# A change to a kernel

A Trainium2 kernel in Tile. Each change is traced through the code before it is run; then its result is given, and at the end why.

## The inputs

From the reference program:

~~~python
D_MODEL = 1024
BATCH = 1
SEQ = 128
DEPTH = 2
DEC_BATCH = 1
DEC_SEQ = 512
PAST_LEN = 128
GRID_W = 64
N_AH_LAYERS = (DEPTH + 1) // 2
N_ML_LAYERS = DEPTH // 2
A_HEADS = 4
A_KV_HEADS = 2
A_GROUP = A_HEADS // A_KV_HEADS
A_HEAD_DIM = 128
A_Q = A_HEADS * A_HEAD_DIM
A_KV = A_KV_HEADS * A_HEAD_DIM
Q_BLOCK = 128
ROPE_THETA = 10000.0
HY_CH = D_MODEL // 2
HY_BANDS = 8
HY_EMB = 1 + 2 * HY_BANDS
HY_W = 64
HY_TARGET = 1e-2
HY_FAST_PCT = 0.3
HY_SLOW_PCT = 1.5
HY_MAX_DECAY = math.log(HY_TARGET) / HY_FAST_PCT
HY_MIN_DECAY = math.log(HY_TARGET) / HY_SLOW_PCT
AH_IN = A_Q + 2 * A_KV + 3 * HY_CH
AH_OUT = A_Q + HY_CH
ML_HEADS = 8
ML_HEAD_DIM = D_MODEL // ML_HEADS
ML_W = ML_HEADS * ML_HEAD_DIM
ML_IN = 4 * ML_W + 4 * ML_HEADS
ML_CHUNK = 64
D_FF = 2816
NORM_EPS = 1e-6
NEG_BIG = -1e30
kernel_name = 'hybrid_diffusion_step'
~~~

The reference program's inputs, by name, type and shape:

~~~text
x_prompt: float32 [1, 128, 1024]
x_sample: float32 [1, 512, 1024]
cache_attn_k: float32 [1, 1, 128, 2, 128]
cache_attn_v: float32 [1, 1, 128, 2, 128]
state_mlstm_C: float32 [1, 1, 2, 8, 128, 128]
state_mlstm_n: float32 [1, 1, 2, 8, 128]
state_mlstm_m: float32 [1, 1, 2, 8]
c: float32 [1, 1024]
c_ctx: float32 [1024]
w_mod: float32 [2, 1024, 6144]
b_mod: float32 [2, 6144]
norm_mix_pre: float32 [2, 1024]
norm_mix_post: float32 [2, 1024]
norm_ffn_pre: float32 [2, 1024]
norm_ffn_post: float32 [2, 1024]
ffn_w_up: float32 [2, 1024, 5632]
ffn_conv_w: float32 [2, 3, 5632]
ffn_conv_b: float32 [2, 5632]
ffn_w_down: float32 [2, 2816, 1024]
ah_w_in: float32 [1, 1024, 2560]
ah_w_out: float32 [1, 1024, 1024]
attn_q_norm: float32 [1, 128]
attn_k_norm: float32 [1, 128]
hy_conv_w: float32 [1, 3, 1536]
hy_conv_b: float32 [1, 1536]
hy_w1: float32 [1, 17, 64]
hy_b1: float32 [1, 64]
hy_w2: float32 [1, 64, 64]
hy_b2: float32 [1, 64]
hy_w3: float32 [1, 64, 1024]
hy_b3: float32 [1, 1024]
hy_sin_freq: float32 [1, 2, 64]
hy_skip: float32 [1, 512]
ml_w_in: float32 [1, 1024, 4128]
ml_b_gates: float32 [1, 32]
ml_conv_w: float32 [1, 3, 2048]
ml_conv_b: float32 [1, 2048]
ml_head_norm: float32 [1, 1024]
ml_w_out: float32 [1, 1024, 1024]
~~~

## The kernel

This version passes the check below. Parts that the changes do not touch are left out, as marked.

~~~python
import math
from contextlib import ExitStack
import numpy as np
import concourse.bass as bass
import concourse.tile as tile
from concourse import mybir
from concourse._compat import with_exitstack
F32 = mybir.dt.float32
FR = mybir.dt.float32r
I32 = mybir.dt.int32
AF = mybir.ActivationFunctionType
ALU = mybir.AluOpType
AX = mybir.AxisListType
P = 128
D = 1024
KT = D // P
LS, LP = 512, 128
# ... lines 18 to 22 left out
HALVES = ((0, 1, 2), (3, 4))
# ... lines 24 to 28 left out
HE = 17
HW = 64
NEG = -1e30
MAGIC = 12582912.0
RSQ = 0x5F3759DF
VEC = {}
_n = 0
for _name, _w in (
    ("g_mix0", 8), ("g_ffn0", 8), ("g_mix1", 8), ("g_ffn1", 8),
    ("fw0", 132), ("fb0", 44), ("fw1", 132), ("fb1", 44),
# ... lines 39 to 45 stand in the diff
NV = _n
def bc(ap, shape):
    return ap.broadcast_to(list(shape))
class Order:
    LAT = 125.0
    def __init__(self):
        self.t = dict.fromkeys(("PE", "DVE", "ACT", "POOL", "SP"), 0.0)
        self.wrote = {}
        self.last = {}
        self.sides = []
        self.ready = set()
        self.cap = {"mm": 3, "aux": 2}
        self.slots = {k: [0.0] * n for k, n in self.cap.items()}
        self.fin = 0.0
        self.cold = 4500.0
        self.after = None
# ... lines 62 to 65 left out
    def blocks(ap):
# ... lines 67 to 69 left out
        for st, n in d[1:]:
            if st > 0:
                hi += st * (n - 1)
            else:
                lo += st * (n - 1)
# ... lines 75 to 83 left out
    def issue(self, eng, cost, outs, ins, lat=0.0):
        t = max(self.t[eng], self.avail(ins) + self.LAT)
        for o in outs + [i for i in ins if str(i.space) == bass.MemoryType.PSUM]:
            x = self.last.get(o.name)
            if x is not None and x[1] != eng:
# ... lines 89 to 102 left out
        for o in list(outs) + list(ins):
            x = self.last.get(o.name)
            if x is None or x[0] < f:
# ... lines 106 to 108 left out
        self.after = self.avail(aps)
    def spawn(self, gen, after=()):
        self.sides.append([max(self.clock, self.avail(after)), gen, ()])
    def when(self, s):
# ... lines 113 to 115 left out
        return s[0] if all(k in self.ready for k in r) else None
    def step(self, s):
# ... lines 118 to 121 left out
        except StopIteration:
            self.sides = [x for x in self.sides if x is not s]
# ... lines 124 to 126 left out
        if self.after is not None:
# ... lines 128 to 130 left out
        elif d is not None:
            s[0] = self.clock + d
        self.fin = keep
    def pump(self):
        while True:
            for s in self.sides:
                w = self.when(s)
                if w is not None and w <= self.clock:
# ... lines 139 to 142 left out
    def first(self):
        return min(((w, n) for n, w in enumerate(map(self.when, self.sides)) if w is not None), default=(None, 0))
    def advance(self):
        w, n = self.first()
        assert w is not None, [(x[1].__name__, x[2]) for x in self.sides]
        self.step(self.sides[n])
    def until(self, t):
        self.pump()
        while True:
            w, n = self.first()
            if w is None or w >= max(t, self.clock):
                return
            self.step(self.sides[n])
    def need(self, keys):
        for k in keys:
            while k not in self.ready:
                self.advance()
    def drain(self):
        while self.sides:
            self.advance()
    def take(self, kind):
        while not self.slots[kind]:
# ... lines 165 to 171 left out
    def gave(self, kind, ap):
        self.slots[kind].append(self.last[ap.name][0])
class Lane:
    def __init__(self, od, engine, key):
        self.od, self.engine, self.key = od, engine, key
# ... lines 177 to 190 left out
    def __getattr__(self, op):
        f = getattr(self.engine, op)
        def call(*args, **kw):
# ... lines 194 to 198 left out
            if op == "dma_start":
# ... lines 200 to 202 left out
                self.od.dma = max(getattr(self.od, "dma", 0.0), self.od.t["SP"], self.od.avail(ins)) + n / 400.0
                f_ = self.od.dma + 2000.0
# ... lines 205 to 217 left out
class Task:
    def __init__(self, run, src=None, prep=None, hold=False, keys=()):
        self.run, self.src, self.prep, self.hold, self.keys = run, src, prep, hold, keys
        self.w = None
class Bunch:
    def __init__(self, nc, od):
        self.tensor = nc.tensor
        self.vector, self.scalar = Lane(od, nc.vector, "DVE"), Lane(od, nc.scalar, "ACT")
        self.gpsimd, self.sync = Lane(od, nc.gpsimd, "POOL"), Lane(od, nc.sync, "SP")
@with_exitstack
def hybrid_step(ctx: ExitStack, tc: tile.TileContext, A: dict, O: dict):
    od = Order()
    nc = Bunch(tc.nc, od)
# ... lines 231 to 236 stand in the diff
    mmp = ctx.enter_context(tc.tile_pool(name="mmp", bufs=3, space=bass.MemoryType.PSUM))
    auxp = ctx.enter_context(tc.tile_pool(name="auxp", bufs=2, space=bass.MemoryType.PSUM))
    def const(shape, name, src=None, dt=F32):
        t = cst.tile(shape, dt, tag=name, name=name)
        if src is not None:
            nc.sync.dma_start(t, src)
        return t
    def page(name, dt=F32):
# ... lines 245 to 252 stand in the diff
        return t
    def aux(name):
        t = auxp.tile([P, 512], F32, tag="aux", name=name)
        od.got("aux", t)
        return t
    def MM(out, lhsT, rhs, start=True, stop=True):
        r = nc.tensor.matmul(out, lhsT, rhs, start=start, stop=stop)
        n = 1
        for d in rhs.shape[1:]:
            n *= d
        t = max(107.0, n / 2.4 + 2.5)
        t = t if rhs.dtype == FR else max(214.0, 4 * n / 2.4 + 5.0)
        od.issue("PE", t, [out], [lhsT, rhs], 100.0)
        LOG.append((r.ins.name, "PE", od.t["PE"]))
    def TR(out, in_, idn=None):
        r = nc.tensor.transpose(out, in_, ident if idn is None else idn)
# ... lines 269 to 272 left out
    ones = const([P, P], "ones")
    nc.vector.memset(ones, 1.0)
    def V(name, i=0, n=1, p0=0, p1=P):
        o = VEC[name][0]
        return vec[p0:p1, o + i : o + i + n]
    def split(h, l, src):
        nc.scalar.copy(h, src)
        nc.vector.tensor_tensor(l, src, h.bitcast(F32), op=ALU.subtract)
    def rsqrt(ss, n, scale, name, eps=EPS):
        v, y, a = small(name + "v", n), small(name + "y", n), small(name + "a", n)
# ... lines 283 to 285 left out
        for _ in range(3):
# ... lines 287 to 291 left out
    def mm3(out, lhs, rhs, first=True, last=True):
        for q, (a, b) in enumerate(SPLIT3):
            MM(out, lhs[a], rhs[b], first and q == 0, last and q == 2)
    PARTS = ((0, CUT, P), (CUT, T, 512))
    def fm_part(ps, w, act, part):
        c0, c1, o = PARTS[part]
        for k in range(KT):
            if k % 2 == 0:
                od.until(od.avail([x[:, k * P : (k + 2) * P] for x in w] + [x[:, c0:c1] for x in act[k] + act[k + 1]]))
            mm3(ps[:, o : o + c1 - c0], [x[:, k * P : (k + 1) * P] for x in w],
                [x[:, c0:c1] for x in act[k]], k == 0, k == KT - 1)
            if k % 2:
                yield
    def fm_task(src, act, name, evac, needs=()):
        def run(w):
            od.need(needs)
            od.take("mm")
            ps = mm(name)
            yield from fm_part(ps, w, act, 0)
            yield from fm_part(ps, w, act, 1)
            evac(ps[:, P : P + T])
            od.gave("mm", ps)
        return Task(run, src)
    def fm_head(specs, act, needs_a, needs_b):
        st = [None] * len(specs)
        def early(n):
            def run(w):
                od.need(needs_a)
                od.take("mm")
                st[n] = (mm(specs[n][1]), w)
                yield from fm_part(st[n][0], w, act, 0)
            return Task(run, specs[n][0], hold=True)
        def late(n):
            def run(_):
                od.need(needs_b)
                ps, w = st[n]
                yield from fm_part(ps, w, act, 1)
                specs[n][2](ps[:, P : P + T])
                od.gave("mm", ps)
                release()
            return Task(run)
        return [early(n) for n in range(len(specs))] + [late(n) for n in range(len(specs))]
    def tm_tasks(lhs, src, nk, tiles, name, finish, prep=None, needs=lambda k: (), single=False):
        pss = {}
        def make(k):
            def run(w):
                od.need(needs(k))
                for i in tiles:
                    if k == 0:
                        od.take("mm")
                        pss[i] = mm(f"{name}_{i}")
                    a = lhs(k, i)
                    od.until(od.avail(list(w) + list(a)))
                    for q, (x, y) in enumerate(SPLIT3):
                        for n in range(2):
                            s = slice(n * 512, n * 512 + 512)
                            MM(pss[i][:, s], a[x], w[y][:, s], k == 0 and q == 0, k == nk - 1 and q == 2)
                    if k == nk - 1 and single:
                        finish(pss[i], i)
                    yield
                if k == nk - 1 and not single:
                    finish(dict(pss), tiles)
            return Task(run, src(k), prep=None if prep is None else (lambda: prep(k)), keys=needs(k))
        return [make(k) for k in range(nk)]
    def conv(ps, wname, bname, m, nm, name):
        z = page(name)
        w = lambda t: V(wname, t * nm + m)
        nc.scalar.activation(z[:, 0:T], ps, AF.Identity, bias=V(bname, m), scale=w(1))
# ... lines 360 to 362 left out
            nc.vector.scalar_tensor_tensor(
                z[:, a : b - 1], ps[:, a + 1 : b], w(2), z[:, a : b - 1], op0=ALU.mult, op1=ALU.add)
        return z
    cs = const([P, KT, 4], "cs", dt=FR)
    sc = const([P, 16], "sc")
    nc.scalar.activation(sc, V("c", 0, 16), AF.Tanh, scale=0.5)
    nc.vector.scalar_tensor_tensor(sc, sc, 1.0, V("c", 0, 16), op0=ALU.add, op1=ALU.mult)
# ... lines 370 to 439 stand in the diff
        n = len(tiles)
        ss = small(name + "ss", n)
        xn = {}
        for j, i in enumerate(tiles):
            xn[i] = row(f"{name}n{i}") if junk is None else junk
            nc.scalar.activation(xn[i], xs[i], AF.Square, accum_out=ss[:, j : j + 1])
            if junk is not None:
                xn[i] = xs[i]
        yield
        r = rsqrt(ss, n, 1.0 / D, name)
        for j, i in enumerate(tiles):
            if j % 2:
                nc.vector.tensor_scalar(xn[i], xs[i], r[:, j : j + 1], None, op0=ALU.mult)
            else:
                nc.scalar.mul(xn[i], xs[i], r[:, j : j + 1])
        yield [("mod", l, s), ("mod", l, s + 1)]
        sh, gs = mods[l, s], mods[l, s + 1]
        for i in tiles:
            g = 0 if i < 4 else 1
            tk = slice(i * P, (i + 1) * P)
            od.side_after(xn[i])
            for b in range(2):
                yield "aux"
                ps = aux(f"{name}t{i}{b}")
# ... lines 464 to 467 left out
                for q in range(4):
                    k = 4 * b + q
                    t = slice(q * P, (q + 1) * P)
                    nc.vector.tensor_scalar(y[:, t], ps[:, t], gs[:, k, g : g + 1], sh[:, k, g : g + 1],
                                            op0=ALU.mult, op1=ALU.add)
                od.gave("aux", ps)
                for q in range(4):
                    k = 4 * b + q
                    split(act[k][0][:, tk], act[k][1][:, tk], y[:, q * P : (q + 1) * P])
                yield 0
            od.ready.add((key, l, i))
    def boundary(pss, tiles, l, s, xs, nxt, name, key):
        n = len(tiles)
        ss = small(name + "ss", n)
        t = {}
        for j, i in enumerate(tiles):
            t[i] = row(f"{name}t{i}")
            nc.scalar.activation(t[i], pss[i], AF.Square, accum_out=ss[:, j : j + 1])
            if xs[i] is None:
                xs[i] = row(f"x{i}")
                nc.sync.dma_start(xs[i], A["x"][i * P : (i + 1) * P, :])
        yield
        r = rsqrt(ss, n, 1.0 / D, name)
        yield [("mod", l, s)]
        for j, i in enumerate(tiles):
            nc.vector.scalar_tensor_tensor(t[i], pss[i], r[:, j : j + 1], mods[l, s, 0 if i < 4 else 1],
                                           op0=ALU.mult, op1=ALU.mult)
            od.gave("mm", pss[i])
        for i in tiles:
            nc.vector.tensor_tensor(xs[i], xs[i], t[i], op=ALU.add)
            if nxt is None:
                nc.sync.dma_start(O["y"][i * P : (i + 1) * P, :], xs[i])
        if nxt is None:
            return
        yield
        yield from pre_norm(xs, tiles, l + (s == 5), 3 if s == 2 else 0, nxt, name + "n", key)
# ... lines 504 to 508 left out
    def sin_arg(ps, fname, bname, name):
        x = page(name + "x")[:HW, :T]
        k = page(name + "k")[:HW, :T]
        nc.vector.tensor_scalar(x, ps, V(bname, 0, 1, 0, HW), V(fname, 0, 1, 0, HW), op0=ALU.add, op1=ALU.mult)
# ... lines 513 to 518 left out
    def block(b):
        if b == 4:
            return slice(LS, T)
        t0 = (b // 2) + 2 * P * (b % 2)
        return slice(t0, t0 + 2 * P - 1, 2)
    hy = {}
    def forward(ft, src_c, src_s, cols, C, S, name):
        n = cols.stop - cols.start
        for comp, src, dst in ((0, src_c, C), (1, src_s, S)):
            yield "mm"
            ps = mm(f"{name}f{comp}")
            for par in range(2):
                for q in range(2):
                    o = (par * 2 + comp) * 256 + ft * P
                    MM(ps[:, par * 512 : par * 512 + n], hy["dft"][q][:, o : o + P],
                       src[par * 2 + q][:, cols], q == 0, q == 1)
            t = page(f"{name}o{comp}")[:, 0:n]
            nc.scalar.copy(t, ps[:, 512 : 512 + n])
# ... lines 537 to 541 left out
            od.gave("mm", ps)
            yield
    def filters():
        z, w, w3 = hy["z"], hy["w"], hy["w3"]
        src, wt = z[:HE], w[:HE, 0:HW]
        for n, (fn, bn) in enumerate((("hf0", "hb1"), ("hf1", "hb2"))):
            yield "mm"
            ps = mm(f"hyp{n}")
            MM(ps[:HW, 0:512], wt, src[:, 0:512])
            MM(ps[:HW, 512:T], wt, src[:, 512:T])
            x = sin_arg(ps[:HW, 0:T], fn, bn, f"hys{n}")
            od.gave("mm", ps)
            h = page(f"hyh{n}")
            nc.scalar.activation(h[:HW, :T], x, AF.Sin)
            src, wt = h[:HW], w[:HW, HW : 2 * HW]
# ... lines 557 to 559 left out
        c = slice(0, HC)
        for b in range(5):
            yield "mm"
            ps = mm(f"hyf{b}")
            for n in range(2):
                MM(ps[:, n * 512 : n * 512 + 512], h[: HW + 1, block(b)], w3[: HW + 1, n * 512 : n * 512 + 512])
# ... lines 566 to 569 left out
            nc.scalar.copy(fb[:, c], ps[:, 512:1024])
            nc.vector.tensor_tensor(s_[:, c], ps[:, 0:512], fb[:, c], op=ALU.add)
            nc.vector.tensor_tensor(d_[:, c], ps[:, 0:512], fb[:, c], op=ALU.subtract)
            od.gave("mm", ps)
# ... lines 574 to 579 left out
        yield act_keys("am", 0, range(NTT))
        G = []
        for ft in range(2):
            gc, gs = row(f"gc{ft}"), row(f"gs{ft}")
            yield from forward(ft, hs, hd, c, gc, gs, f"g{ft}")
            G.append((gc, gs))
        gp = row("gp")
        yield "mm"
        ps = mm("gpp")
        for q, s_ in enumerate((hs[4], hd[4])):
            MM(ps[:, q * 512 : q * 512 + 512], hy["dfp"][:, q * P : (q + 1) * P], s_[:, c])
        nc.scalar.copy(gp, ps)
        od.gave("mm", ps)
        hy["G"], hy["gp"] = G, gp
        od.ready.add("G")
    vx, vt, yv, mix = {}, {}, {}, {}
    def gated_value(i, z1, zv):
# ... lines 597 to 606 left out
        for b in range(5):
            nc.scalar.copy(vt[b][:, i * P : (i + 1) * P], ps[:, b * P : (b + 1) * P])
        od.gave("mm", ps)
        od.ready.add(("vt", i))
    def load_idft():
        hy["dfi"] = [row(f"dfi{q}") for q in range(2)]
# ... lines 613 to 616 left out
    def inverse(i, ab, yp):
        ch = slice(i * P, (i + 1) * P)
        cl = (i % 2) * P
        ps = mm(f"iy{i}")
        for par in range(2):
            for n, (ft, comp) in enumerate(((0, 0), (0, 1), (1, 0), (1, 1))):
                o = (par * 2 + comp) * 256
                MM(ps[:, par * 256 : par * 256 + 256],
                   ab[par * 2 + comp][:, ft * 256 + cl : ft * 256 + cl + P],
                   hy["dfi"][ft][:, o : o + 256], n == 0, n == 3)
        for q in range(2):
            MM(ps[:, 512:T], yp[q][:, ch], hy["dip"][:, q * P : (q + 1) * P], q == 0, q == 1)
        ys = vx[i][:, 0:LS].rearrange("p (t a) -> p t a", a=2)
        nc.vector.scalar_tensor_tensor(ys, ys, V("hskip", i), ps[:, 0:LS].rearrange("p (a t) -> p t a", a=2),
                                       op0=ALU.mult, op1=ALU.add)
        nc.vector.scalar_tensor_tensor(vx[i][:, LS:T], vx[i][:, LS:T], V("hskip", i), ps[:, LS:T],
                                       op0=ALU.mult, op1=ALU.add)
        od.gave("mm", ps)
        od.ready.add(("y", i))
    def long_conv():
        yield ["G"]
        G, gp = hy["G"], hy["gp"]
        yield "mm"
        ps = mm("vpp")
        for q in range(2):
            MM(ps[:, q * 512 : q * 512 + 512], hy["dfp"][:, q * P : (q + 1) * P], vt[4][:, 0:HC])
        vp = row("vpc")
        nc.scalar.copy(vp, ps)
        od.gave("mm", ps)
# ... lines 646 to 653 left out
        for hf in range(2):
            cols = slice(hf * 256, hf * 256 + 256)
            ab = [page(f"ab{hf}{q}")[:, 0:512] for q in range(4)]
            for ft in range(2):
                C, S = page(f"vc{ft}{hf}")[:, 0:512], page(f"vs{ft}{hf}")[:, 0:512]
                yield from forward(ft, vt, vt, cols, C, S, f"v{ft}{hf}")
                two = lambda x: x.rearrange("p (a b) -> p a b", a=2)
                gc, gs = (two(x)[:, :, cols] for x in G[ft])
# ... lines 662 to 668 left out
                a, b = slice(0, 256), slice(256, 512)
                o = slice(ft * 256, ft * 256 + 256)
# ... lines 671 to 682 left out
    def hy_out(i, z):
        yield [("y", i)]
        nc.gpsimd.tensor_tensor(vx[i][:, 0:T], z[:, 0:T], vx[i][:, 0:T], op=ALU.mult)
        mix[4 + i] = vx[i]
        od.ready.add(("mix", 4 + i))
    at = {}
    def attn_setup():
        at["rope"] = page("rope")[:, 0:512].rearrange("p (i a b) -> p i a b", i=4, a=2)
        nc.sync.dma_start(at["rope"], A["rope"])
        at["qkg"] = row("qkg")[:, 0:768].rearrange("p (a b) -> p a b", a=6)
# ... lines 693 to 698 left out
    def qkv_evac(ps, i):
        nc.scalar.copy(at["v"][i], ps[:, 768:1024])
        six = lambda x: x.rearrange("p (a b) -> p a b", a=6)
        sq = row(f"qsq{i}")
        n3 = six(sq[:, 0:768])
        nc.scalar.activation(sq[:, 0:768], ps[:, 0:768], AF.Square)
        ss = small(f"qss{i}", 6)
        nc.vector.tensor_reduce(ss, n3, axis=AX.X, op=ALU.add)
        r = rsqrt(ss, 6, 1.0 / DH, f"qn{i}")
        nc.vector.tensor_tensor(n3, six(ps[:, 0:768]), bc(r.unsqueeze(2), [P, 6, P]), op=ALU.mult)
        if i == 4:
            nc.sync.dma_start(O["new_v"], at["v"][i])
        od.gave("mm", ps)
# ... lines 712 to 715 left out
        else:
            t = six(page(f"qrt{i}")[:, 0:384])
            u = six(page(f"qru{i}")[:, 0:384])
            c = bc(at["rope"][:, i, 0, :].unsqueeze(1), [P, 6, 64])
            s = bc(at["rope"][:, i, 1, :].unsqueeze(1), [P, 6, 64])
# ... lines 721 to 729 left out
        tk = slice(i * P, (i + 1) * P)
        for g in range(2):
            yield "aux"
            pt = aux(f"qkt{i}{g}")
            for a in range(3):
                TR(pt[:, a * P : (a + 1) * P], n3[:, 3 * g + a, :])
            for a in range(3):
                nc.scalar.copy(at["T"][3 * g + a][:, tk], pt[:, a * P : (a + 1) * P])
            od.gave("aux", pt)
            yield
        od.ready.add(("qk", i))
    scale = DH ** -0.5
    def scores(kv, i, a):
        h, nm = 2 * kv + a, f"{2 * kv + a}{i}"
        tk = slice(i * P, (i + 1) * P)
# ... lines 745 to 747 left out
        if i < 4:
            MM(ps[:, 0:512], q, k[:, 0:LS])
            MM(ps[:, 512:640], q, at["kc"][:, kv * P : (kv + 1) * P])
        else:
            MM(ps[:, 0:P], q, k[:, LS:T])
        s = ps[:, 0 : nk * P]
        mx, su, rr = small(f"mx{nm}", 1), small(f"su{nm}", 1), small(f"rr{nm}", 1)
# ... lines 755 to 757 left out
        nc.scalar.activation(p, s, AF.Exp, bias=mx, scale=scale, accum_out=su)
        od.gave("mm", ps)
        return p, su, rr
    def attend():
        units = [(kv, i, a) for kv in range(2) for i in range(NTT) for a in range(2)]
        pth, seen = {}, {}
        def transposed(u, p):
            kv, i, a = u
            nk = 5 if i < 4 else 1
            pt = mm(f"pt{kv}{i}{a}")
            for b in range(nk):
                TR(pt[:, b * P : (b + 1) * P], p[:, b * P : (b + 1) * P])
            pth[u] = page(f"pt{kv}{i}{a}")
            nc.scalar.copy(pth[u][:, 0 : nk * P], pt[:, 0 : nk * P])
            od.gave("mm", pt)
        def values(u):
            kv, i, a = u
            nk = 5 if i < 4 else 1
            h, tk = 2 * kv + a, slice(i * P, (i + 1) * P)
# ... lines 777 to 784 left out
            od.gave("aux", po)
            seen[h] = seen.get(h, 0) + 1
            if seen[h] == NTT:
                od.ready.add(("mix", h))
        def unit(u):
# ... lines 790 to 801 left out
            yield "aux"
            values(u)
        for u in units:
            od.spawn(unit(u))
    def out_proj(mix, wname, order, l, nxt, xs, halves, name):
        r = []
        key = lambda k: ("mix", l, order[k]) if l else ("mix", order[k])
        cur = {}
        for half in halves:
            c0, c1 = half[0] * P, half[-1] * P + P
            def prep(k, c0=c0, c1=c1, name=name):
                hh, hl = page(f"{name}h{k}{c0}", FR), page(f"{name}l{k}{c0}", FR)
                split(hh[:, 0 : c1 - c0], hl[:, 0 : c1 - c0], mix[order[k]][:, c0:c1])
                cur[c0, k] = hh, hl
            r += tm_tasks(
                lambda k, i, c0=c0: [x[:, i * P - c0 : i * P - c0 + P] for x in cur[c0, k]],
                lambda k: A[wname][order[k] * P : (order[k] + 1) * P, :], KT, half, f"{name}{half[0]}",
                lambda ps, t: od.spawn(boundary(ps, t, l, 2, xs, nxt(), f"{name}p{t[0]}", "af")),
                prep=prep, needs=lambda k, n=len(half): [key(q) for q in range(KT)] if n == 3 else [key(k)])
        return r
    def act_keys(tag, l, tiles):
        return [(tag, l, i) for i in tiles]
    def up_specs(l, act, hid):
        specs = []
        st = {}
        def gate(j):
            def f(ps):
                g = conv(ps, f"fw{l}", f"fb{l}", j, 2 * NJ, f"zg{l}{j}")
                nc.scalar.activation(g[:, 0:T], g[:, 0:T], AF.Gelu)
                st[j] = g
            return f
        def value(j):
            def f(ps):
                v = conv(ps, f"fw{l}", f"fb{l}", NJ + j, 2 * NJ, f"zu{l}{j}")
                hid[j] = page(f"hid{l}{j}")
                nc.gpsimd.tensor_tensor(hid[j][:, 0:T], st.pop(j)[:, 0:T], v[:, 0:T], op=ALU.mult)
            return f
        for j in range(NJ):
            specs.append((A["w_up"][l, j], f"g{l}{j}", gate(j)))
            specs.append((A["w_up"][l, NJ + j], f"u{l}{j}", value(j)))
        return specs
    def weave(tasks, extra, start):
        out = list(tasks[:start])
        rest = tasks[start:]
        n = 0
        for q, t in enumerate(rest):
            out.append(t)
            while n < len(extra) and n * len(rest) < (q + 1) * len(extra):
                out.append(extra[n])
                n += 1
        return out + extra[n:]
    NPRE = 3
    def ffn(l, act, nxt, xs, extra):
        hid, cur = {}, {}
        specs = up_specs(l, act, hid)
        ka, kb = act_keys("af", l, HALVES[0]), act_keys("af", l, HALVES[1])
        ts = fm_head(specs[:NPRE], act, ka, kb)
        ts += [fm_task(s, act, n, f) for s, n, f in specs[NPRE:]]
        ts = weave(ts, extra, 2 * NPRE)
        for half in HALVES:
            c0, c1 = half[0] * P, half[-1] * P + P
            def prep(k, c0=c0, c1=c1):
                hh, hl = page(f"hh{l}{k}{c0}", FR), page(f"hl{l}{k}{c0}", FR)
                split(hh[:, 0 : c1 - c0], hl[:, 0 : c1 - c0], hid[k][:, c0:c1])
                cur[c0, k] = hh, hl
            ts += tm_tasks(
                lambda k, i, c0=c0: [x[:, i * P - c0 : i * P - c0 + P] for x in cur[c0, k]],
                lambda k: A["w_down"][l, k * P : (k + 1) * P, :], NJ, half, f"dn{l}{half[0]}",
                lambda ps, t: od.spawn(boundary(ps, t, l, 5, xs, nxt and nxt(), f"f{l}p{t[0]}", "am")),
                prep=prep)
        return ts
    class Lazy:
        def __init__(self, name):
            self.name, self.t = name, None
        def __call__(self):
            if self.t is None:
# ... lines 878 to 885 left out
    def gates(pg):
        gi, gf = page("gi")[:R, :T], page("gf")[:R, :T]
        nc.scalar.activation(gi, pg[0:R], AF.Identity, bias=V("gb", 0, 1, 0, R))
        nc.scalar.activation(gf, pg[64 : 64 + R], AF.Identity, bias=V("gb", 0, 1, 64, 64 + R))
        od.spawn(gate_chain(gi, gf))
    def gate_chain(gi, gf):
# ... lines 892 to 897 left out
        mp, dm, ws = small("mp", 5)[:R], small("dm", 5)[:R], small("ws", 5)[:R]
# ... lines 899 to 902 left out
        nc.scalar.activation(t1, t1, AF.Ln, bias=1.0)
        yield
        nc.vector.scalar_tensor_tensor(lf, gf, 0.0, t1, op0=ALU.min, op1=ALU.subtract)
        f8, b8 = slice(0, 8), slice(32, 40)
        for rows, d in ((f8, lambda ap: ap), (b8, lambda ap: ap[:, ::-1])):
            nc.vector.tensor_tensor_scan(d(b_[rows]), d(cm[rows]), d(lf[rows]), 0.0, ALU.mult, ALU.add)
            nc.vector.tensor_tensor_scan(d(m_[rows, 0:LS]), d(lf[rows, 0:LS]), d(gi[rows, 0:LS]),
                                         V("m0", 0, 1, rows.start, rows.stop), ALU.add, ALU.max)
# ... lines 911 to 915 left out
        nc.vector.tensor_copy(mp[f8, 0:1], V("m0", 0, 1, 0, 8))
        nc.vector.tensor_copy(mp[f8, 1:4], m_[f8, 127:384:128])
        nc.vector.tensor_copy(mp[b8, 3:4], V("m0", 0, 1, 32, 40))
# ... lines 919 to 927 left out
        nc.vector.tensor_tensor(c5(wi), c5(ng), bc(mp.unsqueeze(2), [R, 5, P]), op=ALU.add)
        nc.vector.tensor_tensor(c5(wt), c5(aa), bc(dm.unsqueeze(2), [R, 5, P]), op=ALU.add)
# ... lines 930 to 936 left out
        mhl = page("mhl", FR)[:104, :T]
        nc.gpsimd.memset(mhl.bitcast(F32), 0.0)
        nc.scalar.copy(mhl[0:R], ng)
        nc.vector.tensor_tensor(mhl[64:104], ng, mhl[0:R].bitcast(F32), op=ALU.subtract)
        sel = cst.tile([104, R], FR, tag="sel", name="sel")
        nc.scalar.copy(sel, V("idst", 0, 40, 0, 104))
        wsd = page("wsd")[:R, 0:80].rearrange("p (d h c) -> p d h c", d=2, h=8)
        for d in range(2):
            nc.vector.tensor_tensor(wsd[:, d], bc(ident[:R, 32 * d : 32 * d + 8].unsqueeze(2), [R, 8, 5]),
                                    bc(ws.unsqueeze(1), [R, 8, 5]), op=ALU.mult)
        yield
        col = row("col")[:, 0:800].rearrange("p (c q g) -> p c q g", c=5, q=4)
        for cc in ((0, 1, 2), (3, 4)):
            yield "aux"
            ps = aux(f"colp{cc[0]}")
            for c in cc:
                for q, src in enumerate((aa, wi, em, wt)):
                    o = (c - cc[0]) * 160 + q * R
                    TR(ps[:, o : o + R], src[:, c * P : (c + 1) * P], ident[:R, :R])
            nc.scalar.copy(col[:, cc[0] : cc[-1] + 1],
                           ps[:, 0 : 160 * len(cc)].rearrange("p (c q g) -> p c q g", c=len(cc), q=4))
            od.gave("aux", ps)
            yield
        yield "aux"
        ps = aux("wsp")
        MM(ps[:, 0:80], ones[:R, :], wsd.rearrange("p d h c -> p (d h c)"))
        wsb = cst.tile([P, 2, 8, 5], F32, tag="wsb", name="wsb")
        nc.scalar.copy(wsb.rearrange("p d h c -> p (d h c)"), ps[:, 0:80])
        od.gave("aux", ps)
        ml.update(mhl=mhl, sel=sel, col=col, wsb=wsb)
        od.ready.add("gates")
    mix1 = {}
    hp = {}
    def head_specs(h):
# ... lines 971 to 978 left out
        def value(ps):
            v = page(f"mvs{h}")
            nc.scalar.copy(v[:, 0:T], ps)
            hp[h, "v"] = v
        def ogate(ps):
# ... lines 984 to 986 left out
            od.spawn(head_mix(h), [o[:, 0:T]])
# ... lines 988 to 991 left out
    def head_mix(h):
# ... lines 993 to 1000 left out
        nc.scalar.copy(v1[:, :, 0:P], c5(ps[:, 0:T]))
        od.gave("mm", ps)
# ... lines 1003 to 1009 left out
        for d in range(2):
            t = page(f"kw{h}{d}")
            nc.vector.tensor_tensor(c5(t[:, 0:T]), c5(ps[:, 0:T]),
                                    bc(col[:, :, 3, 32 * d + h].unsqueeze(2), [P, 5, P]), op=ALU.mult)
            kw.append(t)
        od.gave("mm", ps)
# ... lines 1016 to 1018 left out
        for c in range(5):
            s = slice(c * P, (c + 1) * P)
            MM(ps[:, s], k[:, s], q[:, s])
        ssb = page(f"ss{h}")
        nc.scalar.activation(ssb[:, 0:T], ps[:, 0:T], AF.Copy, scale=0.25 * kscale)
        od.gave("mm", ps)
        yield
        ww = []
        for d in range(2):
# ... lines 1028 to 1030 left out
            lhs = bc(sel[:, g : g + 1], [104, P])
            MM(mb[:, 0:LS], lhs, mhl[:, 0:LS])
            MM(mb[:, LS:T], lhs, mhl[:, LS:T])
            w = page(f"w{h}{d}")
            for c in range(5):
                s = slice(c * P, (c + 1) * P)
                nc.vector.scalar_tensor_tensor(w[:, s], mb[:, s], col[:, c, 0, g : g + 1], msk[:, d, :],
                                               op0=ALU.add, op1=ALU.add)
            od.gave("mm", mb)
# ... lines 1040 to 1044 left out
        for d in range(2):
# ... lines 1046 to 1049 left out
            yield "aux"
            pd = aux(f"dl{nm}")
            for n in range(3):
                c = seq[n]
                MM(pd[:, n * 129 : n * 129 + 129], kw[d][:, c * P : (c + 1) * P], v1[:, c, :])
# ... lines 1055 to 1058 left out
            od.gave("aux", pd)
            yield "aux"
            pc = aux(f"pc{nm}")
            MM(pc[:, 0:P], v1[:, 4, 0:P], kw[d][:, LS:T])
            MM(pc[:, P : P + 1], kw[d][:, LS:T], v1[:, 4, P : P + 1])
            co = page(f"co{nm}")
            nc.scalar.copy(co[:, 0:P], pc[:, 0:P])
            nc.sync.dma_start(O["new_C"][d, h], co[:, 0:P])
            nc.vector.tensor_copy(ml["n"][:, 8 * d + h : 8 * d + h + 1], pc[:, P : P + 1])
            od.gave("aux", pc)
# ... lines 1069 to 1073 left out
            for c in range(4):
                MM(t4[:, c, 0:129], q[:, c * P : (c + 1) * P], cb[:, c, :])
            nc.vector.tensor_tensor(nu[:, 0:4, :], t4[:, :, 0:129],
                                    bc(col[:, 0:4, 1, g].unsqueeze(2), [P, 4, 129]), op=ALU.mult)
            od.gave("mm", ps)
# ... lines 1079 to 1082 left out
            for c in range(4):
                MM(i4[:, c, 0:129], w[:, c * P : (c + 1) * P], v1[:, c, :])
            yield "aux"
            pin = aux(f"pi{nm}")
            MM(pin[:, 0:129], w[:, LS:T], v1[:, 4, :])
            nc.vector.tensor_tensor(nu[:, 0:4, :], nu[:, 0:4, :], i4[:, :, 0:129], op=ALU.add)
            nc.scalar.copy(nu[:, 4, :], pin[:, 0:129])
            od.gave("mm", ps)
            od.gave("aux", pin)
            dn = small(f"dn{nm}", 5)
# ... lines 1093 to 1096 left out
            if d == 0:
                nc.vector.tensor_tensor(c5(hs[:, 0:T]), nu[:, :, 0:P], bc(dn.unsqueeze(2), [P, 5, P]), op=ALU.mult)
            else:
                nc.vector.tensor_tensor(nu[:, :, 0:P], nu[:, :, 0:P], bc(dn.unsqueeze(2), [P, 5, P]), op=ALU.mult)
# ... lines 1101 to 1103 left out
        ss = small(f"hss{h}", 5)
        sq = page(f"hsq{h}")
        for c in range(5):
            s = slice(c * P, (c + 1) * P)
# ... lines 1108 to 1111 left out
        nc.vector.tensor_tensor(c5(hs[:, 0:T]), c5(hs[:, 0:T]), bc(r.unsqueeze(2), [P, 5, P]), op=ALU.mult)
        yield
        yield "mm"
        ps = mm(f"hT{h}")
        for c in range(5):
            TR(ps[:, c * P : (c + 1) * P], hs[:, c * P : (c + 1) * P])
        nc.vector.scalar_tensor_tensor(o[:, 0:T], ps[:, 0:T], V("mnorm", h), o[:, 0:T], op0=ALU.mult, op1=ALU.mult)
        od.gave("mm", ps)
        mix1[h] = o
# ... lines 1121 to 1127 stand in the diff
            z = conv(ps, "hw", "hb", m, 12, f"zh{m}")
            zz[m] = z
            if m >= 8:
                od.spawn(gated_value(m - 8, zz.pop(m - 4), zz.pop(m)))
                if m == 11:
                    od.spawn(hyena_rest())
            elif m < 4:
                od.spawn(hy_out(m, zz.pop(m)))
        return (A["w_u"][m], f"u{m}", f)
    def hyena_rest():
# ... lines 1138 to 1166 stand in the diff
        ml["n"] = const([P, 16], "ntile")
        yield
    tasks.append(Task(consts1))
    hsp = [x for h in range(NMH) for x in head_specs(h)]
    hsp = [(A["w_gate"], "gates", gates)] + hsp
# ... lines 1172 to 1181 stand in the diff
    def fin_n(_):
        nc.sync.dma_start(O["new_n"], ml["n"])
        yield
    tasks.append(Task(fin_n))
    tasks += ffn(1, act3, None, xs, mod_tasks(1, 5))
    wt_tasks = [t for t in tasks if t.src is not None]
    state = {"dma": 0, "split": 0, "live": 0}
    AHEAD, BUFS = 2, 3
# ... lines 1190 to 1217 stand in the diff
        prefetch()
    state["cur"] = 0
    hy["z"], hy["w"], hy["w3"] = page("hyz"), page("hyw"), row("hyw3")
    nc.sync.dma_start(hy["z"][:HE, :T], A["hy_z"])
    nc.sync.dma_start(hy["w"][:HE, 0:HW], A["hy_w1"])
    nc.sync.dma_start(hy["w"][:HW, HW : 2 * HW], A["hy_w2"])
    nc.sync.dma_start(hy["w3"][: HW + 1, :], A["hy_w3"])
    issue(3)
    hy["dft"] = [row(f"dft{q}") for q in range(2)]
    hy["dfp"] = page("dftp")
    od.spawn(filters())
# ... lines 1229 to 1233 left out
    def prologue_x():
        junk = row("junk")
        x = [row(f"xa{i}") for i in range(NTT)]
        for i in range(NTT):
            nc.sync.dma_start(x[i], A["x"][i * P : (i + 1) * P, :])
        od.spawn(pre_norm(x, list(range(NTT)), 0, 0, act0(), "pn0", "am", junk), x)
    od.spawn(load_filters())
    prologue_x()
    for t in tasks:
# ... lines 1243 to 1248 stand in the diff
            release()
    od.drain()
def _consts():
    f64 = np.float64
    out = {"ident": np.eye(P, dtype=np.float32)}
    def parts(n, t, f, sc=1.0):
        a = 2.0 * np.pi * (f[:, None] + 0.5) * t[None, :] / n
        return np.cos(a) * sc, np.sin(a) * sc
# ... lines 1257 to 1289 left out
    row = np.repeat(np.arange(LS // 64), 64).astype(np.float32)
    colp = np.tile(np.arange(64), LS // 64).astype(np.float32)
    inv = (np.float32(10000.0) ** (-np.arange(32, dtype=np.float32) / np.float32(32))).astype(np.float32)
    ang = np.concatenate([row[:, None] * inv, colp[:, None] * inv], -1).astype(np.float32).astype(f64)
    rope = np.stack([np.cos(ang), np.sin(ang)], 1)
    out["rope"] = rope.reshape(4, P, 2, 64).transpose(1, 0, 2, 3)
    cm = np.ones((40, T))
# ... lines 1297 to 1304 left out
    return {k: np.ascontiguousarray(v.astype(np.float32)) for k, v in out.items()}
def _layout(i):
    f = np.float32
    A = _consts()
    A["x"] = np.concatenate([i["x_sample"][0], i["x_prompt"][0]], 0)
    def tiles(w):
        k, m = w.shape
        return np.ascontiguousarray(w.reshape(k // P, P, m // P, P).transpose(2, 1, 0, 3)).reshape(m // P, P, k)
# ... lines 1313 to 1320 stand in the diff
    A["w_out1"] = i["ml_w_out"][0]
    A["w_up"] = np.stack([tiles(i["ffn_w_up"][l]) for l in range(2)])
    A["w_down"] = i["ffn_w_down"]
    ml = i["ml_w_in"][0]
    A["w_ml"] = tiles(ml[:, : 4 * D])
    gate = np.zeros((D, P), f)
    gb = np.zeros((P, 1), f)
    for q in range(4):
        gate[:, 32 * q : 32 * q + 8] = ml[:, 4 * D + 8 * q : 4 * D + 8 * q + 8]
        gb[32 * q : 32 * q + 8, 0] = i["ml_b_gates"][0][8 * q : 8 * q + 8]
    A["w_gate"] = tiles(gate)[0]
    A["hy_w1"], A["hy_w2"] = i["hy_w1"][0], i["hy_w2"][0]
    A["hy_w3"] = np.concatenate([i["hy_w3"][0], i["hy_b3"]], 0)
    A["qk_gain"] = np.broadcast_to(
# ... lines 1335 to 1342 left out
    def put(name, a):
        vec[: a.shape[0], VEC[name][0] : VEC[name][1]] = a
    for l in range(2):
        put(f"g_mix{l}", cols(i["norm_mix_pre"][l]))
        put(f"g_ffn{l}", cols(i["norm_ffn_pre"][l]))
        put(f"fw{l}", cols(i["ffn_conv_w"][l].reshape(-1)))
        put(f"fb{l}", cols(i["ffn_conv_b"][l]))
    put("hw", cols(i["hy_conv_w"][0].reshape(-1)))
    put("hb", cols(i["hy_conv_b"][0]))
    put("hskip", cols(i["hy_skip"][0]))
    put("mw", cols(i["ml_conv_w"][0].reshape(-1)))
    put("mb", cols(i["ml_conv_b"][0]))
    put("mnorm", cols(i["ml_head_norm"][0]))
    put("gb", gb)
    m0 = np.zeros((40, 1), f)
    m0[0:8, 0], m0[32:40, 0] = i["state_mlstm_m"][0, 0, 0], i["state_mlstm_m"][0, 0, 1]
    put("m0", m0)
    put("c", np.stack([cols(i["c"][0]), cols(i["c_ctx"])], 2).reshape(P, 16))
    put("hf0", i["hy_sin_freq"][0, 0][:, None])
    put("hf1", i["hy_sin_freq"][0, 1][:, None])
    put("hb1", i["hy_b1"][0][:, None])
    put("hb2", i["hy_b2"][0][:, None])
    ids = np.zeros((P, 40), f)
    ids[0:40] = np.eye(40)
    ids[64:104] = np.eye(40)
    put("idst", ids)
    comb = np.zeros((5, 2), f)
# ... lines 1370 to 1375 stand in the diff
    "y": (T, D), "new_k": (P, 256), "new_v": (P, 256),
    "new_C": (2, 8, P, P), "new_n": (P, 16), "new_m": (16, 1),
}
def kernel(**inputs):
    import concourse.bacc as bacc
    from concourse.bass_utils import run_bass_kernel_spmd
    arrays = _layout({k: np.asarray(v) for k, v in inputs.items()})
    nc = bacc.Bacc("TRN2", target_bir_lowering=False, num_devices=1)
    A = {k: nc.dram_tensor(f"in_{k}", a.shape, mybir.dt.from_np(a.dtype), kind="ExternalInput").ap()
         for k, a in arrays.items()}
# ... lines 1386 to 1390 left out
    return (
        y[LS:].reshape(1, LP, D),
        y[:LS].reshape(1, LS, D),
# ... lines 1394 to 1399 left out
~~~

## The check

Each version is built for the chip and then run in the instruction-level simulator with its race detector on. The run must end, and the outputs must be finite and agree with the reference within bounds. A version can fail by a data race, a semaphore race, a deadlock, NaN or inf, wrong values, a read of memory that it has not written, or a refusal by the build. The simulator fills memory that was never written with NaN and refuses most reads of bytes that still belong to an earlier tile. Tile gives a tile its slot at its first write; tiles of one tag take their slots in the order in which the code first writes them, while other ready work may be reordered; a deadlock over slots is found when the kernel is built.

## Change 1, to the kernel above

~~~diff
--- before.py
+++ after.py
@@ -39,7 +39,7 @@
     ("hw", 36), ("hb", 12), ("hskip", 4),
     ("mw", 48), ("mb", 16), ("mnorm", 8), ("gb", 1), ("m0", 1),
     ("c", 16), ("hf0", 1), ("hb1", 1), ("hf1", 1), ("hb2", 1),
-    ("idst", 40), ("comb", 2),
+    ("idst", 40), ("comb", 2), ("bm0", 48), ("bm1", 48),
 ):
     VEC[_name] = (_n, _n + _w)
     _n += _w
@@ -231,6 +231,7 @@
     ctx.enter_context(tc.manual_schedule())
     cst = ctx.enter_context(tc.tile_pool(name="cst", bufs=1))
     wp = ctx.enter_context(tc.tile_pool(name="wp", bufs=3))
+    rw = ctx.enter_context(tc.tile_pool(name="rw", bufs=4))
     rp = ctx.enter_context(tc.tile_pool(name="rp", bufs=11))
     pp = ctx.enter_context(tc.tile_pool(name="pp", bufs=45))
     sp = ctx.enter_context(tc.tile_pool(name="sp", bufs=24))
@@ -245,8 +246,8 @@
         return pp.tile([P, 648], dt, tag="pg", name=name)
     def row(name, dt=F32):
         return rp.tile([P, D], dt, tag="row", name=name)
-    def small(name, n=64, dt=F32):
-        return sp.tile([P, 64], dt, tag="sm", name=name)[:, :n]
+    def small(name, n, dt=F32):
+        return sp.tile([P, 8], dt, tag="sm", name=name)[:, :n]
     def mm(name):
         t = mmp.tile([P, 1024], F32, tag="mm", name=name)
         od.got("mm", t)
@@ -370,70 +371,97 @@
     nc.vector.tensor_scalar(sc, sc, 0.5, None, op0=ALU.mult)
     split(cs[:, :, 0:4:2], cs[:, :, 1:4:2], sc.rearrange("p (k s) -> p k s", s=2))
     mods = {}
-    def mod_gate(l, s, r):
-        for g in range(2):
-            t = row(f"gw{l}{s}{g}")
-            for n in range(2):
-                c = slice(n * 512, n * 512 + 512)
-                yield "aux"
-                pb = aux(f"modb{l}{s}{g}{n}")
-                MM(pb, bc(V("comb", g, 1, 0, 5), [5, P]), r[0:5, c])
-                nc.scalar.copy(t[:, c], pb)
-                od.gave("aux", pb)
-                yield
-            mods[l, s, g] = t
-        od.ready.add(("mod", l, s))
-    def mod_finish(l, s, r, later):
-        if s in (2, 5):
-            post = row(f"modn{l}{s}")
-            nc.sync.dma_start(post[0:5, :], A["post_mix" if s == 2 else "post_ffn"][l])
-            nc.vector.tensor_tensor(r[0:5, :], r[0:5, :], post[0:5, :], op=ALU.mult)
-            yield
-            if later:
-                mods[l, s] = r
-                od.ready.add(("modr", l, s))
-            else:
-                yield from mod_gate(l, s, r)
-            return
-        yield
-        yield "aux"
-        pt = aux(f"modt{l}{s}")
-        for k in range(KT):
-            MM(pt[:, 2 * k : 2 * k + 2], r[0:5, k * P : (k + 1) * P], V("comb", 0, 2, 0, 5))
+    def mod_shift(l, s, pt, bias):
         m = const([P, KT, 2], f"mod_{l}{s}")
         pt3 = pt[:, 0:16].rearrange("p (k s) -> p k s", s=2)
+        if bias:
+            nc.vector.tensor_tensor(m, pt3, bc(V(f"bm{l}", 8 * s, 8).unsqueeze(2), [P, KT, 2]), op=ALU.add)
+        src = m if bias else pt3
         if s in (1, 4):
             g = V(("g_mix" if s == 1 else "g_ffn") + str(l), 0, 8).unsqueeze(2)
-            nc.vector.scalar_tensor_tensor(m, pt3, 1.0, bc(g, [P, KT, 2]), op0=ALU.add, op1=ALU.mult)
-        else:
+            nc.vector.scalar_tensor_tensor(m, src, 1.0, bc(g, [P, KT, 2]), op0=ALU.add, op1=ALU.mult)
+        elif not bias:
             nc.vector.tensor_copy(m, pt3)
         od.gave("aux", pt)
         mods[l, s] = m
         od.ready.add(("mod", l, s))
-    def mod_tasks(l, s, later=False):
+    def mod_early(l, s):
         st = {}
+        def finish():
+            r = st["r"]
+            yield
+            yield "aux"
+            pt = aux(f"modt{l}{s}")
+            for k in range(KT):
+                MM(pt[:, 2 * k : 2 * k + 2], r[0:5, k * P : (k + 1) * P], V("comb", 0, 2, 0, 5))
+            mod_shift(l, s, pt, False)
         def make(n, k):
             def run(w):
                 if k == 0:
                     od.take("aux")
                     st["acc"] = aux(f"mod{l}{s}{n}")
+                acc = st["acc"]
                 od.until(od.avail(w))
                 for j in range(2):
                     for q in range(2):
-                        MM(st["acc"][0:4, :], cs[:, 2 * k + j, :], w[q][:, j * 512 : j * 512 + 512],
+                        MM(acc[0:4, :], cs[:, 2 * k + j, :], w[q][:, j * 512 : j * 512 + 512],
                            k == 0 and j == 0 and q == 0, k == 3 and j == 1 and q == 1)
                 if k == 3:
                     if n == 0:
                         st["r"] = row(f"modr{l}{s}")
                         nc.sync.dma_start(st["r"][4:5, :], A["b_mod"][l : l + 1, s * D : (s + 1) * D])
-                    nc.scalar.copy(st["r"][0:4, n * 512 : n * 512 + 512], st["acc"][0:4, :])
-                    od.gave("aux", st["acc"])
+                    nc.scalar.copy(st["r"][0:4, n * 512 : n * 512 + 512], acc[0:4, :])
+                    od.gave("aux", acc)
                     if n == 1:
-                        od.spawn(mod_finish(l, s, st["r"], later))
+                        od.spawn(finish())
                 yield
             src = A["w_mod"][l, k * 256 : (k + 1) * 256, s * D + n * 512 : s * D + n * 512 + 512]
             return Task(run, src.rearrange("(j p) c -> p j c", p=P))
         return [make(n, k) for n in range(2) for k in range(4)]
+    def mod_tasks(l, s, keys=()):
+        acc = []
+        def finish():
+            yield
+            if s not in (2, 5):
+                yield "aux"
+                pt = aux(f"modt{l}{s}")
+                for k in range(KT):
+                    for g in range(2):
+                        MM(pt[:, 2 * k + g : 2 * k + g + 1], acc[g][:, k * P : (k + 1) * P], ones[:, 0:1])
+                mod_shift(l, s, pt, True)
+                return
+            gain = row(f"modn{l}{s}")
+            src = A["post_mix" if s == 2 else "post_ffn"][l : l + 1, :]
+            nc.sync.dma_start(gain, src.broadcast_to([P, D]))
+            for g in range(2):
+                t = row(f"gate{l}{s}{g}")
+                nc.sync.dma_start(t[0:1, :], A["b_mod"][l : l + 1, s * D : (s + 1) * D])
+                for n in range(2):
+                    c = slice(n * 512, n * 512 + 512)
+                    yield "aux"
+                    pb = aux(f"modb{l}{s}{g}{n}")
+                    MM(pb, ones, acc[g][:, c], True, False)
+                    MM(pb, ones[0:1, :], t[0:1, c], False, True)
+                    nc.vector.tensor_tensor(t[:, c], pb, gain[:, c], op=ALU.mult)
+                    od.gave("aux", pb)
+                mods[l, s, g] = t
+            od.ready.add(("mod", l, s))
+        def make(k):
+            def go(w):
+                if k == 0:
+                    od.need(keys)
+                    acc.extend(row(f"acc{l}{s}{g}") for g in range(2))
+                    nc.vector.tensor_scalar(acc[0], w, sc[:, 0:1], None, op0=ALU.mult)
+                    nc.scalar.mul(acc[1], w, sc[:, 1:2])
+                else:
+                    c = sc[:, 2 * k : 2 * k + 2]
+                    nc.vector.scalar_tensor_tensor(acc[0], w, c[:, 0:1], acc[0], op0=ALU.mult, op1=ALU.add)
+                    nc.scalar.mul(w, w, c[:, 1:2])
+                    nc.gpsimd.tensor_tensor(acc[1], acc[1], w, op=ALU.add)
+                if k == KT - 1:
+                    od.spawn(finish(), acc)
+            return Task(None, A["w_mod"][l, k * P : (k + 1) * P, s * D : (s + 1) * D], prep=go, keys=keys)
+        return [make(k) for k in range(KT)]
     def new_act(name):
         return [(page(f"{name}h{k}", FR), page(f"{name}l{k}", FR)) for k in range(KT)]
     def pre_norm(xs, tiles, l, s, act, name, key, junk=None):
@@ -1121,7 +1149,7 @@
         od.ready.add(("mix", 1, h))
     tasks = []
     act0 = Lazy("a0")
-    tasks += mod_tasks(0, 0) + mod_tasks(0, 1)
+    tasks += mod_early(0, 0) + mod_early(0, 1)
     zz = {}
     def u_spec(m):
         def f(ps):
@@ -1138,29 +1166,28 @@
         yield [("vt", i) for i in range(4)]
         yield from long_conv()
     ms = [x for i in range(4) for x in (4 + i, 8 + i)]
-    k0, k1 = ["G"] + act_keys("am", 0, HALVES[0]), act_keys("am", 0, HALVES[1])
+    k0, k1 = act_keys("am", 0, HALVES[0]), act_keys("am", 0, HALVES[1])
     tasks += fm_head([u_spec(m) for m in ms[:NPRE]], act0, k0, k1)
-    tasks += [fm_task(*u_spec(m)[:1], act0, *u_spec(m)[1:]) for m in ms[NPRE:] + [0, 1, 2, 3]]
+    tasks += [fm_task(*u_spec(m)[:1], act0, *u_spec(m)[1:]) for m in ms[NPRE:]]
     qs = []
     for half in ((0, 1), (2, 3), (4,)):
         qs.append(tm_tasks(lambda k, i: [x[:, i * P : (i + 1) * P] for x in act0[k]],
                            lambda k: A["w_in0"][k * P : (k + 1) * P, 0:D], KT, half, f"qkv{half[0]}",
                            lambda ps, i: od.spawn(qkv_evac(ps, i)), single=True))
     def begin_attn(_):
-        od.need([("mix", i) for i in range(4, 8)])
         attn_setup()
         yield
     def spawn_attn(_):
         attend()
         yield
-    md = [t for s in (2, 3, 4) for t in mod_tasks(0, s)]
-    tasks += qs[0][:-1] + [Task(begin_attn)] + qs[0][-1:] + qs[1] + weave(qs[2], md[:12], 0)
-    tasks += [Task(spawn_attn)] + md[12:]
+    md = mod_tasks(0, 3) + mod_tasks(0, 4) + mod_tasks(0, 2, [("y", i) for i in range(4)])
+    x0 = [fm_task(*u_spec(m)[:1], act0, *u_spec(m)[1:]) for m in range(4)]
+    tasks += [Task(begin_attn)] + qs[0] + qs[1] + qs[2] + [Task(spawn_attn)] + weave(x0, md, 0)
     xs = [None] * NTT
     act1 = Lazy("a1")
     tasks += out_proj(mix, "w_out0", [4, 5, 6, 7, 0, 1, 2, 3], 0, act1, xs, HALVES, "o0")
     act2 = Lazy("a2")
-    md = [t for l, s in ((0, 5), (1, 0), (1, 1), (1, 2), (1, 3), (1, 4)) for t in mod_tasks(l, s, (l, s) == (1, 2))]
+    md = [t for l, s in ((0, 5), (1, 0), (1, 1)) for t in mod_tasks(l, s)]
     tasks += ffn(0, act1, act2, xs, md)
     def consts1(_):
         ml["msk"] = const([P, 2, P], "msk", A["tmask"])
@@ -1172,10 +1199,8 @@
     ka, kb = act_keys("am", 1, HALVES[0]), act_keys("am", 1, HALVES[1])
     ts = fm_head(hsp[:NPRE], act2, ka, kb)
     ts += [fm_task(s, act2, n, f) for s, n, f in hsp[NPRE:]]
-    def gate_bc(_):
-        od.spawn(mod_gate(1, 2, mods[1, 2]))
-        yield
-    ts.insert(12, Task(gate_bc))
+    md = [t for s in (3, 4, 2) for t in mod_tasks(1, s)]
+    ts = weave(ts, md, 8)
     tasks += ts
     act3 = Lazy("a3")
     tasks += out_proj(mix1, "w_out1", list(range(8)), 1, act3, xs, ((0, 1), (2,), (3, 4)), "o1")
@@ -1190,28 +1215,31 @@
     def issue(n):
         while state["dma"] < min(n, len(wt_tasks)):
             t = wt_tasks[state["dma"]]
-            t.raw = wp.tile([P, 1024], F32, tag="raw", name=f"wr{state['dma']}")
+            t.raw = rw.tile([P, 1024], F32, tag="raw", name=f"wr{state['dma']}")
             three = len(t.src.shape) == 3
             nc.sync.dma_start(t.raw.rearrange("p (j c) -> p j c", j=2) if three else t.raw, t.src)
             state["dma"] += 1
     def prefetch():
         n = state["cur"]
-        while state["split"] < min(n + 1 + AHEAD, len(wt_tasks)) and state["live"] < BUFS:
+        while state["split"] < len(wt_tasks) and state["live"] < BUFS:
             q = state["split"]
-            if q == n:
-                od.need(wt_tasks[q].keys)
-            elif not all(k in od.ready for k in wt_tasks[q].keys):
+            t = wt_tasks[q]
+            if q <= n:
+                od.need(t.keys)
+            elif not all(k in od.ready for k in t.keys):
                 return
             issue(q + 1)
-            t = wt_tasks[q]
-            h = wp.tile([P, 1024], FR, tag="wh", name=f"wh{q}")
-            l = wp.tile([P, 1024], FR, tag="wl", name=f"wl{q}")
-            split(h, l, t.raw)
-            t.w = (h, l)
-            if t.prep is not None:
-                t.prep()
+            if t.run is None:
+                t.prep(t.raw)
+            else:
+                h = wp.tile([P, 1024], FR, tag="wh", name=f"wh{q}")
+                l = wp.tile([P, 1024], FR, tag="wl", name=f"wl{q}")
+                split(h, l, t.raw)
+                t.w = (h, l)
+                if t.prep is not None:
+                    t.prep()
+                state["live"] += 1
             state["split"] += 1
-            state["live"] += 1
             issue(state["split"] + 3)
     def release():
         state["live"] -= 1
@@ -1243,6 +1271,8 @@
         if t.src is not None:
             state["cur"] = wt_tasks.index(t)
         prefetch()
+        if t.run is None:
+            continue
         for _ in t.run(t.w):
             od.pump()
         if t.src is not None and not t.hold:
@@ -1313,8 +1343,7 @@
     def cols(v):
         return v.reshape(-1, P).T
     A["w_mod"], A["b_mod"] = i["w_mod"], i["b_mod"]
-    A["post_mix"] = np.repeat(i["norm_mix_post"][:, None], 5, 1)
-    A["post_ffn"] = np.repeat(i["norm_ffn_post"][:, None], 5, 1)
+    A["post_mix"], A["post_ffn"] = i["norm_mix_post"], i["norm_ffn_post"]
     A["w_in0"] = i["ah_w_in"][0]
     A["w_u"] = tiles(i["ah_w_in"][0][:, D:])
     A["w_out0"] = i["ah_w_out"][0]
@@ -1370,6 +1399,8 @@
     comb[[0, 1, 4], 0] = 1.0
     comb[[2, 3, 4], 1] = 1.0
     put("comb", comb)
+    for l in range(2):
+        put(f"bm{l}", cols(i["b_mod"][l]))
     A["vec"] = vec
     return {k: np.ascontiguousarray(v) for k, v in A.items()}
 _OUTS = {
~~~

### Trace

1. The hunks in order.
- `VEC`: `bm0`, `bm1`, 48 columns each.
- New pool `rw`, `bufs=4`; `raw` leaves `wp`.
- `small`: [P, 64] becomes [P, 8]; `n` is required.
- `mod_gate`, `mod_finish` give way to `mod_shift`, `mod_early` (old PE path) and a new `mod_tasks`: two `acc` rows, `gain` and `gate` rows (tag `row`), `aux` tiles.
- `mod_early` for (0,0), (0,1).
- `"G"` leaves `k0`; the wait on `("mix", 4..7)` leaves `begin_attn`; the `x0` tasks move behind `spawn_attn`, woven with `md`; (0,2) waits on `("y", i)`.
- `gate_bc` removed; (1,3), (1,4), (1,2) woven into the head tasks.
- `issue`, `prefetch`: `run is None` tasks call `prep(t.raw)`; the `AHEAD` bound goes.
- Main loop skips `run is None`.
- Host: `post_*` unrepeated, `bm{l}` filled.

2. SBUF per partition, in bytes. `wp` 2 tags × 3 × 4096 = 24576; `rw` 16384; `rp` 11 × 4096 = 45056; `pp` 45 × 2592 = 116640; `sp` 24 × 32 = 768. Sum 203424. Before: 36864 + 45056 + 116640 + 6144 = 204704. The pools shrink by 1280 if `sm` is not padded above 32; `vec` grows by 384. Net −896. The full `cst` list is left out. At a slot size of 128 the change is −3072 + 4096 + 384 = +1408, against roughly 208 KiB usable by the Trainium skill's "SBUF — State Buffer"; 205728 plus about 6.8 KiB of constants stays below about 212,800. The printed `small` calls ask for 1, 5, 6 or `n` ≤ 6, all within 8.

3. Values of a shift, s not in (2, 5). `sc` column 2k+g is chunk k of group g, from the `np.stack(..., 2).reshape(P, 16)`. k=0: `acc[0] = w·sc[:,0]`, `acc[1] = w·sc[:,1]`. k=7: columns 14, 15. `acc[g][p, c]` sums over k; `MM(pt[:, 2k+g], acc[g][:, kP:(k+1)P], ones[:, 0:1])` sums over p, giving output channel kP+m on partition m. Each of the 16 matmuls has start and stop set; by "PSUM — Partial Sum Buffer" the first flag clears bits and leaves data, so columns 0 to 15 all survive for `pt3`. Bias: `V(f"bm{l}", 8*s, 8)` is `cols(b_mod[l])` columns 8s..8s+7, element (8s+k)·128+p, the right channel; s=4 reaches column 39 of 48. The gain step then uses `src = m`.

4. In-place scaling: `nc.scalar.mul(w, w, c[:, 1:2])` follows the VectorE read of `w` and precedes the GpSimd add. Is the VectorE read overtaken? All three name the tile `t.raw`, so Tile draws the write-after-read and read-after-write edges. GpSimd touches only SBUF here (`acc[1]`, `w`).

5. Gates, s in (2, 5). `MM(pb, ones, acc[g][:, c], True, False)` writes the column sums on 128 partitions; `MM(pb, ones[0:1, :], t[0:1, c], False, True)` adds the bias row, written by the DMA into `t[0:1, :]`. VectorE then overwrites `t[:, c]` with one PSUM input and `gain`, filled on all partitions by the broadcast DMA; the DMA page allows a repeating source. n=1 reads `t[0:1, 512:1024]`, untouched by n=0. The two matmuls use K=128 and K=1, both from partition 0, so both sit at row position 0 and complete in program order by the TensorE page. The result is (sum + bias) × gain, as before.

6. `prefetch`. A `run is None` task leaves `live` unchanged, so the loop runs through such tasks until three split tasks are live. `raw` has 4 slots and `issue(split + 3)` holds three ahead of the one consumed. A task whose keys are missing returns early when `q > n`. Each `raw` is read before index +4 is written in code order.

7. Weave of `x0` (4) with `md` (24): the test n·4 < (q+1)·24 puts 6 after each. Order: u0, (0,3) k0–5, u1, (0,3) k6–7 and (0,4) k0–3, u2, (0,4) k4–7 and (0,2) k0–1, u3, (0,2) k2–7. While qkv tasks k5..k7 of `qs[2]` drain, u0, u1, u2 become live in turn; (0,3) k0–5 are traced between u0 and u1, so its `acc` rows are first written near the end of `qs[2]`. `("y", i)` comes from `long_conv`, spawned at m == 11, earlier, and needing only `"G"` and `vt`: `od.need` can advance it.

8. Row slots, 11. With the `mix` wait gone, attention overlaps the long convolution. Possibly live at `qs[0]`: `dft` 2, `gc`/`gs` 4, `gp`, `vpc`, `dfi` 2, `qkg`, then `qsq0`, `qsq1`: more than 11 if all overlap. Is that a cycle? An excess allocation waits for a release. It deadlocks where the releasing reader stands behind the blocked writer in an engine's queue under `tc.manual_schedule()`. `qsq0` is written by ScalarE `Square`; `forward` uses `nc.scalar.copy` later on the same engine to progress towards freeing `dft` and `G`. So the cycle exists if `qsq{i}` is the twelfth live row in code order and the last reader of every holder stands behind it. That depends on how far `long_conv` was pumped, on where `load_idft` is called and on the kinds of `hs`, `hd`, `yp`; those lines (557–579, 646–682, 693–698) are left out. `long_conv` is spawned just before `begin_attn`, and each qkv half runs 8 × 2 × 6 matmuls first with `od.pump()` after each tile, so much of it is traced before `qsq0`. The key `[("y", i) ...]` on (0,2) holds its five rows (`acc` 2, `gain`, `gate` 2) back until the convolution is over.

9. Removal of `"G"` from `k0`: `fm_head` holds all three `mm` slots while `filters` needs one. `late` needs `k1` only, from `pre_norm`, which uses `aux`; the slots come back through `od.gave("mm", ps)`. `long_conv` keeps its own `yield ["G"]`.

10. Later phases. Layer 1 heads: (1,3), (1,4) hold 2 rows each briefly; (1,2) peaks at 5 rows beside `xs` 5 and `col` 1, total 11, once earlier `acc` rows and the `boundary` rows are released. In `ffn`: `xs` 5 + (l,5) 5 = 10, plus 2 of the next `acc` if (1,0) starts before `finish` of (0,5) ends: 12. Beside its rows, the finish needs only `aux`, SP, PE and VectorE. The `gate` row DMAs could lose their slots to `acc` of (1,0), which itself frees only after its own finish; weave spacing is 24 tasks over 41, so (1,0) k0 comes about two fm tasks after (0,5) k7, though prefetch traces both without a pump if adjacent. `finish` is a side spawned after `acc`; in code order g=0 reads `acc[0]` fully before `gate` 1 is allocated, so the count there is `xs` 5, `acc[1]`, `gain`, gate 0, new `acc` 2, gate 1 = 11. The earlier 12 was too high; it fits only if the (0,2) gate rows are already released, which happens at the second `boundary`.

11. Weighing. Values, operands and PSUM flags close on printed lines. The open risk is a slot deadlock on `row` (steps 8, 10) or on the 45 pages, neither shown to be certain. The riskiest new access is `t[0:1, c]` read as bias and then overwritten, closed by the write coming from `pb`, which depends on that matmul. The forecast is a pass, with a build-time deadlock as the leading alternative.

Verdict before the run: it passes the check (chance of passing: 57 in 100).

### Result

The version passed the check.

## Why change 1 passed

A near version deadlocked:

~~~text
DeadlockException: Deadlock detected!
Tile gate120_9013 (needed by I-9014, InstDMACopy from kernel.py::194) is waiting for a slot of tag 'row' of pool 'rp' (bufs=11); all of that tag's slots are held by acc120_8315, acc121_8316, acc130_8958, acc131_8959, col_8827, modn12_9011, x0_3268, x1_3272, x2_3276, x3_3601, x4_3605.
If the tiles on a line above must be live at the same time, raise bufs= for their tag or give some of them another tag.
  line 1418, in kernel: with tile.TileContext(nc) as tc:
~~~

From that version to this one:

~~~diff
--- before.py
+++ after.py
@@ -1200,5 +1200,5 @@
     ts = fm_head(hsp[:NPRE], act2, ka, kb)
     ts += [fm_task(s, act2, n, f) for s, n, f in hsp[NPRE:]]
-    md = [t for s in (2, 3, 4) for t in mod_tasks(1, s)]
+    md = [t for s in (3, 4, 2) for t in mod_tasks(1, s)]
     ts = weave(ts, md, 8)
     tasks += ts
~~~

The place that the message names is the tag `row`, with `bufs=11`. The rule comes from the message: a tile waits for a slot of its tag, and the build fails when no holder can be released.

The line `for s in (3, 4, 2)` puts the gate modulation last among the head tasks. A shift's `finish` allocates no row, so two neighbouring accumulations need `xs` 5 + `col` 1 + `acc` 4 = 10. The gate's `finish` has no successor in `md`: `xs` 5, `col`, `acc` 2, `modn12`, `gate120` = 10.

With `(2, 3, 4)`, `prefetch` opened (1,3) before `finish` of (1,2) wrote its gate row. The message lists the holders: acc120, acc121, acc130, acc131, col, modn12, x0 to x4, 11 in all. `gate120` is the twelfth. `acc[0]` is read again at n=1, behind `MM(pb, ones[0:1, :], t[0:1, c], False, True)`, which needs `gate120`. The (1,3) rows likely wait on work queued behind that `finish`; the message does not name it. The build found this, so no program resulted.

The passing kernel keeps a gate before a shift in `ffn`, (0,5) then (1,0). There `col` does not exist yet: 5 + 2 + 2 + 1 + 1 = 11 fits exactly, provided the (0,2) gate rows and the `boundary` rows are already released.

The trace in hindsight. Step 10 decided it by counting rows, but its condition "once earlier `acc` rows ... are released" was never tied to the order `(3, 4, 2)`. One count there is false: "(1,2) peaks at 5 rows ... total 11"; `acc[0]` is last read before `gate` 1 is written, so 4 rows and 10 in total are needed. The first 12 for `ffn` makes the same overcount, and the step withdraws it itself. Step 8's "each qkv half runs 8 × 2 × 6 matmuls" is false for the half `(4,)`, which has one tile and runs 8 × 6. The pool sums of step 2 and the weave order of step 7 recount correctly. Step 11 named `t[0:1, c]` as the riskiest access; the near version points to row slots. Step 8 rested on left-out lines, step 2 on constants that are partly left out. The pass settles the row, page and space doubts for this build; step 5's matmul pair on a chip is not run.

To carry over. When a change reorders or prefetches tasks that share one pool tag, count the live tiles at each allocation that a finishing step needs before it can free its inputs. Include the tiles of the next task, which prefetch may open first, and long-lived ones such as `xs` and `col`.
